# A change to a kernel

A Trainium2 kernel in Tile for eight cores. Each change is traced through the code before it is run; then its result is given, and at the end why.

## The inputs

From the reference program:

~~~python
D_MODEL = 1024
BATCH = 1
SEQ = 256
DEPTH = 2
HEAD_DIM = 64
RET_HEADS = 4
RET_DIM = RET_HEADS * HEAD_DIM
SSD_HEADS = 8
SSD_HEAD_DIM = 64
SSD_INNER = SSD_HEADS * SSD_HEAD_DIM
SSD_GROUPS = 2
SSD_STATE = 64
SSD_CONV = 4
SSD_CONV_DIM = SSD_INNER + 2 * SSD_GROUPS * SSD_STATE
SB_HEADS = 4
SB_DIM = SB_HEADS * HEAD_DIM
D_MIX = RET_DIM + SSD_INNER + SB_DIM
IN_SPLITS = (RET_DIM, RET_DIM, RET_DIM, RET_DIM, SSD_INNER, SSD_CONV_DIM, SSD_HEADS, SB_DIM, SB_DIM, SB_DIM)
D_IN = 4 * RET_DIM + SSD_INNER + SSD_CONV_DIM + SSD_HEADS + 3 * SB_DIM
CHUNK = 128
Q_BLOCK = 128
D_FF = 3584
N_EXPERTS = 8
TOP_K = 2
ROPE_BASE = 10000.0
EPS = 1e-6
N_DENSE = (DEPTH + 1) // 2
N_MOE = DEPTH // 2
kernel_name = 'hybrid_retention_ssd_stickbreaking_moe'
_drawn_inputs = setup_float32
def setup_float32(seed: int = 0) -> dict:
    key = jax.random.key(0)
    ks = jax.random.split(key, 20)
    f32 = jnp.float32
    nrm = lambda k, shape, fan: jax.random.normal(k, shape, f32) * (fan ** -0.5)
    gain = lambda k, shape: 1.0 + 0.02 * jax.random.normal(k, shape, f32)
    dt = jnp.exp(jax.random.uniform(ks[6], (DEPTH, SSD_HEADS), f32) * (math.log(0.1) - math.log(0.001)) + math.log(0.001))
    return {
        'x': jax.random.normal(ks[0], (BATCH, SEQ, D_MODEL), f32),
        'norm1_w': gain(ks[1], (DEPTH, D_MODEL)),
        'w_in': nrm(ks[2], (DEPTH, D_MODEL, D_IN), D_MODEL),
        'ret_norm_w': gain(ks[3], (DEPTH, RET_DIM)),
        'ssd_conv_w': nrm(ks[4], (DEPTH, SSD_CONV, SSD_CONV_DIM), SSD_CONV),
        'ssd_conv_b': 0.01 * jax.random.normal(ks[5], (DEPTH, SSD_CONV_DIM), f32),
        'ssd_dt_bias': dt + jnp.log(-jnp.expm1(-dt)),
        'ssd_a_log': jnp.log(jax.random.uniform(ks[7], (DEPTH, SSD_HEADS), f32, 1.0, 16.0)),
        'ssd_d': gain(ks[8], (DEPTH, SSD_HEADS)),
        'ssd_norm_w': gain(ks[9], (DEPTH, SSD_INNER)),
        'w_out': nrm(ks[10], (DEPTH, D_MIX, D_MODEL), D_MIX),
        'norm2_w': gain(ks[11], (DEPTH, D_MODEL)),
        'ffn_w_gate': nrm(ks[12], (N_DENSE, D_MODEL, D_FF), D_MODEL),
        'ffn_w_up': nrm(ks[13], (N_DENSE, D_MODEL, D_FF), D_MODEL),
        'ffn_w_down': nrm(ks[14], (N_DENSE, D_FF, D_MODEL), D_FF),
        'moe_router': nrm(ks[15], (N_MOE, D_MODEL, N_EXPERTS), D_MODEL),
        'moe_w_gate': nrm(ks[16], (N_MOE, N_EXPERTS, D_MODEL, D_FF), D_MODEL),
        'moe_w_up': nrm(ks[17], (N_MOE, N_EXPERTS, D_MODEL, D_FF), D_MODEL),
        'moe_w_down': nrm(ks[18], (N_MOE, N_EXPERTS, D_FF, D_MODEL), D_FF),
        'final_norm_w': gain(ks[19], (D_MODEL,)),
    }
def setup_float32(seed=0):
    import zlib
    import numpy as np
    out = dict(_drawn_inputs(seed))
    spreads = {}
    factors = {'ret_norm_w': 3.046, 'ssd_conv_b': 3.13, 'ssd_d': 3.156, 'final_norm_w': 2.837}
    for name, (base, spread) in spreads.items():
        noise = np.random.default_rng([zlib.crc32(name.encode()), seed]).standard_normal(out[name].shape)
        drawn = base * np.exp(spread * noise) if base else spread * noise
        out[name] = jnp.asarray(drawn.astype(out[name].dtype))
    for name, factor in factors.items():
        out[name] = (out[name] * factor).astype(out[name].dtype)
    return out
def setup_inputs():
    return {k: jnp.asarray(v).astype(jnp.bfloat16) for k, v in setup_float32(0).items()}
~~~

## The kernel

This version passes the check below. Parts that the changes do not touch are left out, as marked.

~~~python
import ml_dtypes
import numpy as np
import concourse.bass as bass
from concourse import mybir
AF = mybir.ActivationFunctionType
OP = mybir.AluOpType
AX = mybir.AxisListType
BF = mybir.dt.bfloat16
F32 = mybir.dt.float32
I32 = mybir.dt.int32
EIGHT = ("core_a", "core_b", "hbm")
EPS = 1e-6
NEG = -1e30
CAP = 128
NBUF = 14
EXPLN = "natural_log_exp_and_others"
SILU = "silu_and_others"
def input_shard_spec():
    return {
        "norm2_w": (None, EIGHT),
        "ret_norm_w": (None, ("core_a", "core_b")),
        "ssd_dt_bias": (None, EIGHT),
# ... lines 23 to 60 left out
def kernel(tc, ins, outs):
# ... lines 62 to 71 left out
    with tc.sbuf_pool(name="cst", bufs=1) as cst, tc.sbuf_pool(name="wbig", bufs=1) as wb, \
            tc.sbuf_pool(name="wk", bufs=1) as wk, tc.psum_pool(name="ps", bufs=1) as pp:
        TAGS = {"A": 4, "B": 2, "C": 1, "W": 1}
        cyc = [0]
        def ps(cols=512, dt=F32, tag=None):
            if tag is None:
                tag = "AAAABBC"[cyc[0] % 7]
                cyc[0] += 1
            return pp.tile([128, cols], dt, name="ps" + tag, tag=tag, bufs=TAGS[tag])
        def wt(shape, dt, name, tag=None, bufs=1):
            return wk.tile(shape, dt, name=name, tag=tag or name, bufs=bufs)
        def cs(shape, dt, name, tag=None):
            return cst.tile(shape, dt, name=name, tag=tag or name, bufs=1)
        def PRE(name):
            tc.keep_in_program_order(nc.scalar.preload_act_table_set(name))
# ... lines 87 to 96 left out
        WD = [[], []]
        trig = cs([128, 256], F32, "trig")
        half_ = 2312 * blk + 64 * hq
        def load_win(l):
            src = w_in[l].rearrange("(k p) e -> p k e", p=128)
            wa = wb.tile([128, 2, 8, 256], BF, name=f"wa_{l}", tag="wbuf", bufs=NBUF)
            wc = wb.tile([128, 4096], BF, name=f"wc_{l}", tag="wbuf", bufs=NBUF)
# ... lines 104 to 107 left out
            def ld(dst, src_):
                rec(e.dma_start(out=dst, in_=src_))
# ... lines 110 to 124 left out
            for a in (128, 0):
                nc.gpsimd.tensor_copy(wqk[:, :, a + 64:a + 96], wqk[:, :, a + 32:a + 64])
                nc.gpsimd.tensor_copy(wqk[:, :, a + 96:a + 128], wqk[:, :, a:a + 32])
            return w1, wqk, wv
        st_ = cs([64, 128], BF, "st_")
        nc.gpsimd.memset(st_[:], 0.0)
        cvw, cvb = ins["ssd_conv_w"], ins["ssd_conv_b"]
        sc_b = cs([128, 3, 2], BF, "sc_b")
        for k, nm in enumerate(("ssd_dt_bias", "ssd_a_log", "ssd_d")):
            nc.gpsimd.dma_start(out=sc_b[:, k, :], in_=ins[nm][:, :].rearrange("l o -> (l o)").partition_broadcast(128))
        CV = ((64, 23, 64 * pid), (0, 23, 640 + 64 * grp), (0, 13, 512 + 64 * grp))
        for (c0, r0, off) in CV:
            nc.gpsimd.dma_start(out=st_[r0 + 8:r0 + 10, c0:c0 + 64], in_=cvb[:, bass.ds(off, 64)])
        W = [load_win(0)]
        ident = cs([128, 128], F32, "ident")
        identb, iotab = idb[:, 0:128], idb[:, 128:256]
        ownb, lgam, dbias, kscale, rneg, vmean = pct[:, 0:8], pct[:, 8:9], pct[:, 9:10], pct[:, 10:11], pct[:, 11:12], pct[:, 13:14]
        nones = cs([128, 128], BF, "nones")
        nc.gpsimd.memset(nones[:], -1.0)
        onesb = cs([128, 128], BF, "onesb")
        nc.gpsimd.memset(onesb[:], 1.0)
        epsb = cs([128, 1], F32, "epsb")
        nc.vector.memset(epsb[:], EPS)
# ... lines 148 to 153 left out
        WOD = [[], []]
        def load_wout(l):
            wo = cs([128, 8, 128], BF, f"wo_{l}")
            s = ins["w_out"][l]
            WOD[l].append(nc.sync.dma_start(out=wo[64:128, :, :], in_=s[256:768, :].rearrange("(r p) d -> p r d", p=64)))
            WOD[l].append(nc.sync.dma_start(out=wo[0:64, 0:4, :], in_=s[0:256, :].rearrange("(r p) d -> p r d", p=64)))
            WOD[l].append(nc.sync.dma_start(out=wo[0:64, 4:8, :], in_=s[768:1024, :].rearrange("(r p) d -> p r d", p=64)))
            return wo
        def load_gu(tag, src, cols):
            t = wb.tile([128, 8, 512], BF, name=tag, tag="wbuf", bufs=NBUF)
            s = src.rearrange("(k p) f -> p k f", p=128)
            for hf in range(2):
                PF.append(nc.sync.dma_start(out=t[:, 4 * hf:4 * hf + 4, 0:cols], in_=s[:, 4 * hf:4 * hf + 4, 0:cols]))
            return t
        def load_dn(src, rows):
            t = wb.tile([128, 4, 1024], BF, name="wd", tag="wbuf", bufs=NBUF)
            nf = rows // 128
            for hf in range(2):
                a, b = 2 * hf, min(2 * hf + 2, nf)
                if b > a:
                    PF.append(nc.sync.dma_start(out=t[:, a:b, :], in_=src[a * 128:b * 128, :].rearrange("(f p) d -> p f d", p=128)))
            if rows % 128:
                PF.append(nc.sync.dma_start(out=t[0:rows % 128, nf, :], in_=src[nf * 128:rows, :]))
            return t
# ... lines 178 to 182 left out
        WO = [load_wout(0)]
        PF = []
        FG = load_gu("wg", ins["ffn_w_gate"][0], 448)
        nc.sync.dma_start(out=FG[:, :, 448:512], in_=ins["ffn_w_up"][0].rearrange("(k p) f -> p k f", p=128)[:, :, 384:448])
        FU = load_gu("wu", ins["ffn_w_up"][0], 384)
        FD0 = len(PF)
        FD = load_dn(ins["ffn_w_down"][0], 448)
        FD1 = len(PF)
        WO.append(load_wout(1))
        MG, MU, MD = [], [], []
# ... lines 193 to 205 left out
        SYNC = mybir.DependencyInfo(mybir.DependencyClass.Sync, mybir.DependencyReason.DATA)
        nxt = [FD1]
        def gate(dmas, ins_):
            for d in dmas:
                tc.add_manual_dep(d.ins, ins_.ins.name, SYNC, reason="load window")
        def window(n, ins_):
            gate(PF[nxt[0]:nxt[0] + n], ins_)
            nxt[0] += n
        pw = ps(tag="W")
        wmt = cs([128, 512], BF, "wmt")
        nc.vector.memset(wmt[:], 0.0)
        def warm(n):
            for _ in range(n):
                i = nc.tensor.matmul(pw[:, 0:512], lhsT=identb, rhs=wmt[:], start=True, stop=True)
                tc.keep_in_program_order(i)
        def pow_rstd(out, in_):
            nc.scalar.activation(out, in_, AF.Ln, bias=epsb[0:out.shape[0], :])
            nc.scalar.activation(out, out, AF.Exp, scale=-0.5)
        def bcast(rstd, n, tag, ptag=None):
            p = ps(tag=ptag)
            for i in range(n):
                nc.tensor.matmul(p[:, i * 128:(i + 1) * 128], lhsT=rstd[:, i:i + 1].to_broadcast([128, 128]),
                                 rhs=ident[:], start=True, stop=True)
            sb = wt([128, n * 128], F32, tag)
            nc.scalar.copy(sb[:], p[:, 0:n * 128])
            return sb
        def sigm(e, x):
            nc.scalar.activation(e, x, AF.Exp, scale=-1.0)
            nc.scalar.activation(e, e, AF.Ln, bias=1.0)
            nc.scalar.activation(e, e, AF.Exp, scale=-1.0)
        S1, S2 = [], []
        for l in range(2):
# ... lines 238 to 242 left out
        def exchange(out_t, in_t, a2a=False):
            kw = {"rearrange": "R p S f -> S p R f"} if a2a else {"repeat": "R p f -> S p R f"}
            xn_[0] += 1
            with tc.collective(replica_groups=G8, shared_outs=[out_t], sems=1, stream=f"x{xn_[0]}") as cc:
                (r,) = cc.sems
                inc = cc.remote_dma_broadcast_einops(out_t, in_t, remote_sem=r, **kw)
                cc.wait_inc(r, inc, acquire=[out_t])
        def stats(gat, c0, n):
            v = gat[:, :, c0:c0 + 4].bitcast(F32)
            ss = wt([128, 2], F32, f"ss{n}")
            nc.vector.tensor_reduce(out=ss[:], in_=v.rearrange("p r b -> p b r"), op=OP.add, axis=AX.X)
            rs = wt([128, 2], F32, f"rs{n}")
            pow_rstd(rs[:], ss[:])
            return rs
        def ssq_pay(sq, scale_col, lo, hi, dst, ptag=None):
            p = ps(tag=ptag)
            for b in range(2):
                nc.tensor.matmul(p[:, b:b + 1], lhsT=sq[lo:hi, b * 128:(b + 1) * 128], rhs=scale_col[lo:hi, :], start=True, stop=True)
            return nc.vector.tensor_copy(dst, p[:, 0:2])
        rs0 = wt([128, 2], F32, "rs0")
        ms0 = wt([128, 2], F32, "ms0")
        junk = wt([128, 1024], BF, "junk", "J2")
        n1f = cs([128, 8], F32, "n1f")
        xT0 = wt([128, 8, 260], BF, "xT0", "E2")
        with tc.manual_schedule(engines={mybir.EngineType.PE, mybir.EngineType.DVE, mybir.EngineType.Activation}):
            for _ in range(8):
                nc.tensor.matmul(pw[:, 0:512], lhsT=wmt[:, 0:128], rhs=wmt[:], start=True, stop=True)
            pn1 = ps(1024, BF)
            nc.tensor.transpose(pn1[:, 0:8], stn[:, :], identb[0:8, 0:8])
            nc.vector.tensor_copy(n1f[:], pn1[:, 0:8])
            nc.scalar.activation(junk[:], xtok[:, 0, :], AF.Square, scale=1.0 / 32, accum_out=ms0[:, 0:1])
            nc.scalar.activation(junk[:], xtok[:, 1, :], AF.Square, scale=1.0 / 32, accum_out=ms0[:, 1:2])
            for k in (0, 1, 2, 6, 3, 4, 7, 5):
                p = ps(1024, BF)
                for b in range(2):
                    nc.tensor.transpose(p[:, b * 128:(b + 1) * 128], xtok[:, b, k * 128:(k + 1) * 128], identb)
                if k < 6:
                    nc.vector.tensor_scalar(out=xT0[:, k, 0:256], in0=p[:, 0:256], scalar1=n1f[:, k:k + 1], scalar2=None, op0=OP.mult)
                else:
                    nc.scalar.mul(xT0[:, k, 0:256], p[:, 0:256], n1f[:, k:k + 1])
            for _ in range(4):
                nc.tensor.matmul(pw[:, 0:512], lhsT=identb, rhs=wmt[:], start=True, stop=True)
            pow_rstd(rs0[:], ms0[:])
            nc.scalar.copy(ident[:], identb)
        pidx = cs([128, 1], F32, "pidx")
        iota = cs([128, 128], F32, "iota")
        far = wt([128, 256], F32, "far", "t0")
        dec = cs([128, 384], F32, "dec")
        dbias2 = pct[:, 12:13]
        triu2b = cs([128, 256], BF, "triu2b")
        triub = triu2b[:, 0:128]
        lowb = cs([128, 128], BF, "lowb")
        lnegb = cs([128, 128], BF, "lnegb")
        striub = cs([128, 128], BF, "striub")
        negtri = cs([128, 128], BF, "negtri")
        sbm = cs([128, 384], BF, "sbm")
        kkm = cs([128, 128], F32, "kkm")
        ee = cs([128, 512], F32, "ee")
        def cmp(e, out, op, mul=1.0):
            e.tensor_scalar(out=out, in0=iota[:], scalar1=pidx[:, 0:1], scalar2=mul, op0=op, op1=OP.mult)
        nc.vector.tensor_copy(pidx[:], idb[:, 256:257])
        nc.vector.tensor_copy(iota[:], iotab)
        nc.vector.tensor_scalar(out=triu2b[:].rearrange("p (q t) -> p q t", q=2), in0=iota[:].rearrange("p (o t) -> p o t", o=1).to_broadcast([128, 2, 128]),
                                scalar1=pidx[:, 0:1], scalar2=None, op0=OP.is_ge)
        cmp(nc.vector, lowb[:], OP.is_lt)
        cmp(nc.vector, lnegb[:], OP.is_lt, NEG)
        kkh = cs([128, 64], BF, "kkh")
        nc.vector.tensor_tensor(out=kkh[:], in0=identb[:, 0:64], in1=identb[:, 64:128], op=OP.add)
        nc.vector.tensor_scalar(out=kkm[:].rearrange("p (q t) -> p q t", q=2), in0=kkh[:].rearrange("p (o t) -> p o t", o=1).to_broadcast([128, 2, 64]),
                                scalar1=kscale, scalar2=None, op0=OP.mult)
        cmp(nc.gpsimd, far[:, 0:128], OP.is_lt, 1e30)
        nc.gpsimd.tensor_scalar(out=far[:, 128:256], in0=iota[:], scalar1=pidx[:, 0:1], scalar2=128.0, op0=OP.subtract, op1=OP.add)
        nc.gpsimd.tensor_tensor(out=far[:, 0:128], in0=far[:, 0:128], in1=far[:, 128:256], op=OP.add)
        cmp(nc.gpsimd, sbm[:, 0:128], OP.is_le, NEG)
        nc.gpsimd.tensor_scalar(out=sbm[:, 0:128], in0=sbm[:, 0:128], scalar1=rneg, scalar2=None, op0=OP.min)
        nc.gpsimd.tensor_scalar(out=sbm[:, 128:256], in0=iota[:], scalar1=0.0, scalar2=rneg, op0=OP.mult, op1=OP.add)
        nc.gpsimd.tensor_copy(sbm[:, 256:384], sbm[:, 0:128])
        nc.gpsimd.memset(ee[64:128, 256:512], 0.0)
        cmp(nc.gpsimd, negtri[:], OP.is_le, -1.0)
        def decay():
            nc.scalar.activation(dec[:, 0:128], far[:, 0:128], AF.Exp, scale=lgam, bias=dbias2[:, 0:1])
            nc.scalar.activation(dec[:, 128:256], far[:, 128:256], AF.Exp, scale=lgam, bias=dbias)
            nc.gpsimd.tensor_copy(dec[:, 256:384], dec[:, 0:128])
            cmp(nc.gpsimd, striub[:], OP.is_gt)
        prm = cs([128, 64], F32, "prm")
        prl = cs([128, 5], F32, "prl")
        n1o, n2o, hw = prl[:, 0:1], prl[:, 1:3], prl[:, 3:5]
        sc = cs([128, 3, 2], F32, "sc")
        aneg = cs([128, 2], F32, "aneg")
        ncb1 = cs([128, 2, 2], F32, "ncb1")
        xres = wt([128, 256], F32, "xres")
        dg1 = [cs([64, 4, 64], BF, f"dg1_{l}") for l in range(2)]
        dg2 = [cs([128, 4, 128], BF, f"dg2_{l}") for l in range(2)]
        dgd = [cs([128, 64], BF, f"dgd_{l}") for l in range(2)]
        def conv_rows():
            pprm = ps(1024, BF, tag="B")
            nc.tensor.transpose(pprm[:, 0:64], st_[:, :], identb[0:64, 0:64])
            nc.vector.tensor_copy(prm[:], pprm[:, 0:64])
            for k in range(4):
                nc.vector.tensor_scalar(out=dg1[0][:, k, :], in0=identb[0:64, 0:64], scalar1=prm[0:64, 13 + k:14 + k], scalar2=None, op0=OP.mult)
        def conv_diag():
            for k in range(4):
                nc.scalar.mul(dg2[0][:, k, :], identb, prm[:, 23 + k:24 + k])
        def conv_rest():
            nc.vector.tensor_scalar(out=dgd[0][64:128, :], in0=identb[64:128, 64:128], scalar1=sc[64:128, 2, 0:1], scalar2=None, op0=OP.mult)
            nc.vector.tensor_scalar(out=ncb1[:, 0, :], in0=prm[:, 21:23], scalar1=-1.0, scalar2=None, op0=OP.mult)
            nc.vector.tensor_scalar(out=ncb1[:, 1, :], in0=prm[:, 31:33], scalar1=-1.0, scalar2=None, op0=OP.mult)
        def own_x():
            for b in range(2):
                nc.tensor.matmul(pw[:, 128 + b * 128:256 + b * 128], lhsT=xtok[:, b, bass.ds(128 * pid, 128)], rhs=identb, start=True, stop=True)
            return nc.scalar.copy, (xres[:], pw[:, 128:384])
        def late_params():
            nc.tensor.matmul(pw[:, 0:5], lhsT=stl[0:5, :], rhs=identb[0:5, 0:5], start=True, stop=True)
        def mixer(l, xT, rs, xres):
            w1, wqk, wv = W[l]
            V, A, T, G = nc.vector, nc.scalar, nc.tensor, nc.gpsimd
            mm = dict(skip_group_check=True)
            def proj(wt_, c0, m=128, tag=None):
                p = ps(tag=tag)
                for k in range(8):
                    T.matmul(p[0:m, 0:256], lhsT=wt_[:, k, c0:c0 + m], rhs=xT[:, k, 0:256], start=(k == 0), stop=(k == 7))
                return p
            s2, s1 = S2[l], S1[l]
            zr = wt([128, 256], F32, "zr")
            dtr = wt([128, 2], F32, "dtr")
            dtm = wt([128, 2], F32, "dtm")
            dt_ = wt([128, 2], F32, "dt_")
            a_ = wt([128, 2], F32, "a_")
# ... lines 371 to 375 left out
            lt = wt([128, 384], F32, "lt")
            trb = wt([128, 256], F32, "trb")
            kb = wt([128, 256], F32, "kb")
            qa = wt([128, 256], F32, "qa")
            kk = wt([128, 256], F32, "kk")
            st = wt([128, 384], F32, "st")
            e2, e1 = ee[:, 0:256], ee[0:64, 256:512]
            ez = wt([128, 256], F32, "ez")
            cx = wt([128, 256], BF, "cx")
            bs = wt([64, 256], BF, "bs")
            xdt = wt([128, 2, 64], BF, "xdt")
            mt = wt([128, 384], BF, "mt")
            gy = wt([128, 256], F32, "gy")
            sqs = wt([128, 256], BF, "sqs")
            zm = wt([128, 384], F32, "zm")
            sp = wt([128, 384], BF, "sp")
# ... lines 392 to 397 left out
            pay = pay32[:].bitcast(BF)
            b2, b1 = prm[:, 31 + l:32 + l], prm[0:64, 21 + l:22 + l]
            def scores(p, start):
                T.matmul(p[:, 0:256], lhsT=kk[:, 0:128], rhs=qa[:], start=start, stop=True, **mm)
                T.matmul(p[:, 256:384], lhsT=kk[:, 128:256], rhs=qa[:, 128:256], start=False, stop=True, **mm)
            def weigh(p, v, w, lo=0, first=True):
                T.matmul(p[lo:lo + 64, 0:256], lhsT=v[:, 0, :], rhs=w[:, 0:256], start=first, stop=False, **mm)
                T.matmul(p[lo:lo + 64, 128:256], lhsT=v[:, 1, :], rhs=w[:, 256:384], start=False, stop=True, **mm)
            with tc.manual_schedule(engines={mybir.EngineType.PE, mybir.EngineType.DVE, mybir.EngineType.Activation}):
                pv = ps(tag="C")
                for b in range(2):
                    for k in range(8):
                        T.matmul(pv[:, b * 65:(b + 1) * 65], lhsT=xT[:, k, b * 128:(b + 1) * 128], rhs=wv[:, k, 0:65], start=(k == 0), stop=(k == 7))
                if l == 0:
                    conv_rows()
                    conv_diag()
                pvv = pv[:, 0:130].rearrange("p (b c) -> p b c", b=2)
                V.tensor_tensor(out=dtr[:], in0=pvv[:, :, 64], in1=rs[:], op=OP.mult)
                if l == 0:
                    V.tensor_copy(sc[:], sc_b[:])
                    A.activation(aneg[:], sc[:, 1, :], AF.Exp)
                    V.tensor_scalar(out=aneg[:], in0=aneg[:], scalar1=-1.0, scalar2=None, op0=OP.mult)
                V.tensor_scalar(out=dtr[:], in0=dtr[:], scalar1=sc[:, 0, l:l + 1], scalar2=None, op0=OP.add)
                V.scalar_tensor_tensor(out=dtm[:], in0=dtr[:], scalar=-1.0, in1=dtr[:], op0=OP.mult, op1=OP.min)
                A.activation(dtm[:], dtm[:], AF.Exp)
                A.activation(dtm[:], dtm[:], AF.Ln, bias=1.0)
                if l:
                    rb = bcast(rs, 2, "rb", "A")
                g2 = proj(w1, 128, tag="A")
                if l == 0:
                    rb = bcast(rs, 2, "rb", "A")
                V.tensor_reduce(out=vm[:], in_=pvv[:, :, 0:64], op=OP.add, axis=AX.X)
                V.tensor_scalar(out=vm[:], in0=vm[:], scalar1=vmean, scalar2=None, op0=OP.mult)
                V.scalar_tensor_tensor(out=dt_[:], in0=dtr[:], scalar=0.0, in1=dtm[:], op0=OP.max, op1=OP.add)
                V.tensor_scalar(out=a_[:], in0=dt_[:], scalar1=aneg[:, l:l + 1], scalar2=None, op0=OP.mult)
                V.tensor_copy(ah[:, 0, :], a_[:])
                V.tensor_tensor(out=ah[:, 1, :], in0=a_[:], in1=ah[:, 0, :], op=OP.subtract)
                g1 = proj(wv, 128, 64, tag="A")
                V.tensor_tensor(out=s2[:, 3:259], in0=g2[:, 0:256], in1=rb[:], op=OP.mult)
                V.tensor_tensor(out=s1[:, 3:259], in0=g1[0:64, 0:256], in1=rb[0:64, :], op=OP.mult)
                pa = ps(tag="B")
                T.matmul(pa[:, 0:128], lhsT=identb, rhs=lnegb[:], start=True, stop=False, **mm)
                T.matmul(pa[:, 256:384], lhsT=identb, rhs=lnegb[:], start=False, stop=False, **mm)
                for q in range(2):
                    T.matmul(pa[:, 0:128], lhsT=ah[:, q, 0:1].to_broadcast([128, 128]), rhs=triub, start=False, stop=(q == 1), **mm)
                    T.matmul(pa[:, 128:384], lhsT=ah[:, q, 1:2].to_broadcast([128, 128]), rhs=triu2b[:], start=False, stop=(q == 1), **mm)
                    T.matmul(pa[:, 384:386], lhsT=triub, rhs=ah[:, q, :], start=False, stop=(q == 1), **mm)
                    T.matmul(pa[:, 386:387], lhsT=lowb[:], rhs=ah[:, q, 0:1], start=False, stop=(q == 1), **mm)
                V.tensor_scalar(out=nacs[:, 0:2], in0=pa[:, 384:386], scalar1=-1.0, scalar2=None, op0=OP.mult)
                V.tensor_copy(nacs[:, 2:3], pa[:, 386:387])
                A.activation(lt[:, 0:128], pa[:, 0:128], AF.Exp, bias=nacs[:, 0:1])
                A.activation(lt[:, 128:256], pa[:, 128:256], AF.Exp, bias=nacs[:, 2:3])
                A.activation(lt[:, 256:384], pa[:, 256:384], AF.Exp, bias=nacs[:, 1:2])
                if l == 0:
                    conv_rest()
                pc2 = ps(tag="B")
                for k in range(4):
                    T.matmul(pc2[:, 0:256], lhsT=dg2[l][:, k, :], rhs=s2[:, k:k + 256], start=(k == 0), stop=(k == 3))
                for k in range(4):
                    T.matmul(pc2[0:64, 256:512], lhsT=dg1[l][:, k, :], rhs=s1[:, k:k + 256], start=(k == 0), stop=(k == 3))
                g5 = proj(wqk, 128, tag="A")
                V.tensor_tensor(out=trb[:], in0=trig[:], in1=rb[:], op=OP.mult)
                V.tensor_tensor(out=kb[:], in0=g5[:, 0:256], in1=trig[:], op=OP.mult)
                for b in range(2):
                    V.tensor_scalar(out=vc[:, b, :], in0=pvv[:, b, 0:64], scalar1=vm[:, b:b + 1], scalar2=rs[:, b:b + 1], op0=OP.subtract, op1=OP.mult)
                G.tensor_copy(bv[:], vc[:])
                A.activation(e2, pc2[:, 0:256], AF.Exp, scale=-1.0, bias=ncb1[:, 1, l:l + 1])
                A.activation(e1, pc2[0:64, 256:512], AF.Exp, scale=-1.0, bias=ncb1[0:64, 0, l:l + 1])
                A.activation(ee[:], ee[:], AF.Ln, bias=1.0)
                A.activation(ee[:], ee[:], AF.Exp, scale=-1.0)
                g3 = proj(wqk, 0, tag="A")
                pk = ps(tag="A")
                T.matmul(pk[:, 0:256], lhsT=kkm[:], rhs=kb[:], start=True, stop=True)
                gz = proj(w1, 0, tag="A")
                if l == 0:
                    late_params()
                V.scalar_tensor_tensor(out=cx[:], in0=pc2[:, 0:256], scalar=b2, in1=e2, op0=OP.add, op1=OP.mult)
                V.tensor_tensor(out=kk[:], in0=pk[:, 0:256], in1=rb[:], op=OP.mult)
                V.tensor_tensor(out=qa[:], in0=g3[:, 0:256], in1=trb[:], op=OP.mult)
                V.tensor_tensor(out=zr[:], in0=gz[:, 0:256], in1=rb[:], op=OP.mult)
                V.scalar_tensor_tensor(out=bs[:], in0=pc2[0:64, 256:512], scalar=b1, in1=e1, op0=OP.add, op1=OP.mult)
                pz = ps(tag="C")
                scores(pz, True)
                px = ps(1024, BF, tag="B")
                for b in range(2):
                    T.transpose(px[:, b * 64:(b + 1) * 64], cx[64:128, b * 128:(b + 1) * 128], identb[64:128, 64:128])
                pcb = ps(tag="B")
                T.matmul(pcb[:, 0:256], lhsT=bs[:, 0:128], rhs=cx[0:64, :], start=True, stop=True)
                T.matmul(pcb[:, 256:384], lhsT=bs[:, 128:256], rhs=cx[0:64, 128:256], start=True, stop=True)
                if l == 0:
                    decay()
                    V.tensor_copy(prl[:], pw[:, 0:5])
                A.activation(ez[:], zr[:], AF.Exp, scale=-1.0)
                A.activation(ez[:], ez[:], AF.Ln, bias=1.0)
                V.tensor_tensor(out=zp[:], in0=pz[:, 0:384], in1=sbm[:], op=OP.add)
                A.activation(zm[:], zp[:], AF.Abs)
                A.activation(zm[:], zm[:], AF.Exp, scale=-1.0)
                A.activation(zm[:], zm[:], AF.Ln, bias=1.0)
                A.activation(ez[:], ez[:], AF.Exp, scale=-1.0)
                V.tensor_tensor(out=st[:], in0=pz[:, 0:384], in1=dec[:], op=OP.mult)
                V.tensor_tensor(out=xdt[:], in0=px[:, 0:128].rearrange("p (b c) -> p b c", b=2), in1=dt_[:].rearrange("p (b o) -> p b o", o=1).to_broadcast([128, 2, 64]), op=OP.mult)
                V.tensor_tensor(out=mt[:], in0=pcb[:, 0:384], in1=lt[:], op=OP.mult)
                V.scalar_tensor_tensor(out=sp[:], in0=zp[:], scalar=0.0, in1=zm[:], op0=OP.max, op1=OP.add)
                V.tensor_tensor(out=ez[:], in0=ez[:], in1=zr[:], op=OP.mult)
                T.matmul(pz[:, 0:384], lhsT=identb, rhs=sbm[:], start=False, stop=True, **mm)
                pr = ps(tag="A")
                weigh(pr, vc, st)
                A.activation(sqr[:], pr[0:64, 0:256], AF.Square)
                py = ps(tag="A")
                T.matmul(py[64:128, 0:256], lhsT=dgd[l][64:128, :], rhs=cx[64:128, :], start=True, stop=False, **mm)
                weigh(py, xdt, mt, 64, False)
                pvr = ps(tag="A")
                T.matmul(pvr[0:64, 0:256], lhsT=j64[:], rhs=sqr[:], start=True, stop=True)
                T.matmul(pz[:, 0:384], lhsT=negtri[:], rhs=sp[:], start=False, stop=True, **mm)
                T.matmul(pz[:, 128:256], lhsT=nones[:], rhs=sp[:, 256:384], start=False, stop=True, **mm)
                V.tensor_tensor(out=gy[64:128, :], in0=py[64:128, 0:256], in1=ez[64:128, :], op=OP.mult)
                A.activation(rr[:], pvr[0:64, 0:256], AF.Ln, bias=epsb[0:64, :])
                A.activation(ww[:], pz[:, 0:384], AF.Exp)
                A.activation(rr[:], rr[:], AF.Exp, scale=-0.5)
                A.activation(sqs[64:128, :], gy[64:128, :], AF.Square)
                G.tensor_scalar(out=pay[64:128, 0:256], in0=gy[64:128, :], scalar1=hw[64:128, l:l + 1], scalar2=None, op0=OP.mult)
                V.scalar_tensor_tensor(out=gr[:], in0=ez[0:64, :], scalar=hw[0:64, l:l + 1], in1=pr[0:64, 0:256], op0=OP.mult, op1=OP.mult)
                V.tensor_tensor(out=gr[:], in0=gr[:], in1=rr[:], op=OP.mult)
                po = ps(tag="B")
                weigh(po, bv, ww)
                if l == 0:
                    cp, args = own_x()
                    cp(*args)
                ssq_pay(sqs, s256, 64, 128, pay[:, 256:260].bitcast(F32), "B")
                rin = V.tensor_tensor(out=pay[0:64, 0:256], in0=gr[:], in1=po[0:64, 0:256], op=OP.add)
            if l == 0:
                for d in rare:
                    gate([d], rin)
                gate(WOD[1], rin)
            warm(7)
            window(3 if l == 0 else 4, rin)
            mg32 = wt([128, 8, 130], F32, f"mg{l}", "E1" if l else "E0")
            exchange(mg32[:], pay32[:])
            mg = mg32[:].bitcast(BF)
            sv = mg[:, :, 256:260].bitcast(F32)
            gs = wt([128, 4], F32, "gs")
            wo = WO[l]
            t0 = wt([128, 256], F32, "t0")
            t1 = wt([128, 256], F32, "t1")
            xn = wt([128, 256], F32, f"xmix{l}")
            with tc.manual_schedule(engines={mybir.EngineType.PE, mybir.EngineType.DVE, mybir.EngineType.Activation}):
                pp2, p0, p1, gb = ps(tag="A"), ps(tag="A"), ps(tag="A"), ps(tag="A")
                T.matmul(pp2[:, 0:256], lhsT=ident[:], rhs=xres[:], start=True, stop=False)
                for g in range(2):
                    V.tensor_reduce(out=gs[:, 2 * g:2 * g + 2], in_=sv[:, 4 * g:4 * g + 4, :].rearrange("p r b -> p b r"), op=OP.add, axis=AX.X)
                pow_rstd(gs[:], gs[:])
                for r in range(4):
# ... lines 550 to 554 left out
                for i in range(4):
                    T.matmul(gb[:, i * 128:(i + 1) * 128], lhsT=gs[:, i:i + 1].to_broadcast([128, 128]), rhs=ident[:], start=True, stop=True)
                A.copy(t0[:], p0[:, 0:256])
                A.copy(t1[:], p1[:, 0:256])
                V.tensor_tensor(out=t0[:], in0=t0[:], in1=gb[:, 0:256], op=OP.mult)
                V.tensor_tensor(out=t1[:], in0=t1[:], in1=gb[:, 256:512], op=OP.mult)
                V.tensor_tensor(out=t0[:], in0=t0[:], in1=t1[:], op=OP.add)
                V.tensor_tensor(out=xn[:], in0=pp2[:, 0:256], in1=t0[:], op=OP.add)
            return xn
        sent = []
        def send_x(x, wcol, n):
            pay32 = wt([128, 130], F32, f"payx{n}")
            pay = pay32[:].bitcast(BF)
            sq = wt([128, 256], BF, "sqx")
            nc.scalar.activation(sq[:], x[:], AF.Square)
            nc.vector.tensor_scalar(out=pay[:, 0:256], in0=x[:], scalar1=wcol, scalar2=None, op0=OP.mult)
            rin = ssq_pay(sq, s1024, 0, 128, pay[:, 256:260].bitcast(F32))
            sent.append(rin)
            if n == 1:
                gate(WD[1], rin)
                window(3, rin)
            else:
                window(10, rin)
            warm(9 if n == 1 else 6)
            g32 = wt([128, 8, 130], F32, f"gx{n}", "E0" if n == 2 else "E1")
            exchange(g32[:], pay32[:])
            return g32[:].bitcast(BF)
        x1 = mixer(0, xT0, rs0, xres)
        h1 = send_x(x1, n2o[:, 0:1], 1)
        late = [nc.gpsimd.tensor_scalar(out=dg2[1][:, k, :], in0=identb, scalar1=prm[:, 27 + k:28 + k], scalar2=None, op0=OP.mult) for k in range(4)]
        late += [nc.gpsimd.tensor_scalar(out=dg1[1][:, k, :], in0=identb[0:64, 0:64], scalar1=prm[0:64, 17 + k:18 + k], scalar2=None, op0=OP.mult) for k in range(4)]
        late.append(nc.gpsimd.tensor_scalar(out=dgd[1][64:128, :], in0=identb[64:128, 64:128], scalar1=sc[64:128, 2, 1:2], scalar2=None, op0=OP.mult))
        late.append(nc.gpsimd.tensor_scalar(out=rtr[:], in0=rt_b[:], scalar1=n2o[:, 1:2], scalar2=None, op0=OP.mult))
        for i in late:
            gate([i], sent[0])
        act = wt([128, 4, 256], BF, "act0", "J2")
        rb1 = wt([128, 256], F32, "rb")
        with tc.manual_schedule(engines={mybir.EngineType.PE, mybir.EngineType.DVE, mybir.EngineType.Activation}):
            pd = [ps(tag="A") for _ in range(4)]
            rs1 = stats(h1, 256, 1)
            nc.scalar.preload_act_table_set(SILU)
            def ffn_up(j, tag):
# ... lines 597 to 600 left out
                if j == 3:
                    pb = ps(tag="B")
                    for i in range(2):
                        nc.tensor.matmul(pb[:, i * 128:(i + 1) * 128], lhsT=rs1[:, i:i + 1].to_broadcast([128, 128]), rhs=ident[:], start=True, stop=True)
                    nc.vector.tensor_copy(rb1[:], pb[:, 0:256])
                else:
# ... lines 607 to 613 left out
            def ffn_down(j):
                m = 128 if j < 3 else 64
                for d in range(8):
                    nc.tensor.matmul(pd[d // 2][:, (d % 2) * 256:(d % 2) * 256 + 256], lhsT=FD[0:m, j, d * 128:(d + 1) * 128], rhs=act[0:m, j, :],
                                     start=(j == 3 and d % 2 == 0), stop=(j == 2), skip_group_check=True)
# ... lines 619 to 626 left out
        for q in range(4):
            dst = fpay[:, 2 * q:2 * q + 2, :]
            src = pd[q][:, :].rearrange("p (a t) -> p a t", a=2)
            if q % 2:
                rin = nc.vector.tensor_copy(dst, src)
            else:
                nc.scalar.copy(dst, src)
        window(2, rin)
        warm(8)
        frec = wt([128, 8, 256], BF, "frec", "E2")
# ... lines 637 to 642 left out
        nc.vector.tensor_tensor(out=x2[:], in0=pf[:, 0:256], in1=rb1[:], op=OP.mult)
        nc.vector.tensor_tensor(out=x2[:], in0=x2[:], in1=x1[:], op=OP.add)
        h2 = send_x(x2, n1o, 2)
        rs2 = stats(h2, 256, 2)
        x3 = mixer(1, h2, rs2, x2)
        sq = wt([128, 256], BF, "sqx")
        nc.scalar.activation(sq[:], x3[:], AF.Square)
        mpay32 = wt([128, 146], F32, "mpay")
        mpay = mpay32[:].bitcast(BF)
# ... lines 652 to 659 left out
        nc.vector.tensor_tensor(out=mpay[:, 0:256].rearrange("p (b d) -> p b d", b=2), in0=pt[:, 0:256].rearrange("p (b d) -> p b d", b=2),
                                in1=n2row[:].rearrange("p (o d) -> p o d", o=1).to_broadcast([128, 2, 128]), op=OP.mult)
        rin = nc.scalar.copy(mpay[:, 256:292].bitcast(F32), pl[:, 0:18])
        window(len(PF), rin)
        x3t = wt([128, 256], F32, "x3t")
        nc.scalar.copy(x3t[:], pt[:, 0:256])
        yT = [ps(tag="A"), ps(tag="A")]
        pg = [ps(tag="A"), ps(tag="A")]
# ... lines 668 to 673 left out
        V, A, T, G = nc.vector, nc.scalar, nc.tensor, nc.gpsimd
# ... lines 675 to 693 left out
        with tc.manual_schedule(engines={mybir.EngineType.PE, mybir.EngineType.DVE, mybir.EngineType.Activation}):
            pq = ps(tag="C")
            for _ in range(6):
                T.matmul(pw[:, 0:512], lhsT=identb, rhs=wmt[:], start=True, stop=True)
            V.tensor_reduce(out=st18[:], in_=mgx[:, :, 256:292].bitcast(F32).rearrange("p r c -> p c r"), op=OP.add, axis=AX.X)
            pow_rstd(rs3[:], st18[:, 0:2])
            for b in range(2):
                V.max(out=top[:, b, :], in_=lgr[:, b, :])
            V.tensor_tensor(out=pro[:], in0=lgr, in1=ownb.rearrange("p (o e) -> p o e", o=1).to_broadcast([128, 2, 8]), op=OP.mult)
            V.tensor_reduce(out=le[:], in_=pro[:], op=OP.add, axis=AX.X)
            V.tensor_tensor(out=msko[:], in0=le[:], in1=top[:, :, 1], op=OP.is_ge)
            A.mul(hn[:, 0, 0:6], mgx[:, 0:6, 0:128], rs3[:, 0:1])
# ... lines 706 to 710 left out
            T.matmul(pq[:, 2:3], lhsT=onesb[:], rhs=msko[:, 1:2], start=False, stop=True)
            V.tensor_tensor(out=mskb[:], in0=lgr, in1=top[:, :, 1:2].to_broadcast([128, 2, 8]), op=OP.is_ge)
            V.scalar_tensor_tensor(out=poso[:], in0=pq[:, 0:2], scalar=1.0, in1=msko[:], op0=OP.add, op1=OP.mult)
            V.tensor_scalar(out=cnt[:], in0=pq[:, 2:3], scalar1=float(CAP), scalar2=32.0, op0=OP.min, op1=OP.max)
            for b in range(2):
# ... lines 716 to 725 left out
            for q in range(2):
# ... lines 727 to 730 left out
                for z in range(2):
# ... lines 732 to 736 left out
                    else:
                        V.tensor_copy(dst, src)
            V.scalar_tensor_tensor(out=posb[:], in0=pq[:, 16:32].rearrange("p (b e) -> p b e", b=2), scalar=1.0, in1=mskb[:], op0=OP.add, op1=OP.mult)
            V.tensor_reduce(out=cmx[:], in_=pq[:, 32:40], op=OP.max, axis=AX.X)
            V.tensor_tensor(out=g2_[:], in0=top[:, :, 1], in1=top[:, :, 0], op=OP.subtract)
            V.tensor_tensor(out=le[:], in0=le[:], in1=top[:, :, 0], op=OP.subtract)
            V.tensor_tensor(out=le[:], in0=le[:], in1=rs3[:], op=OP.mult)
            V.tensor_tensor(out=g2_[:], in0=g2_[:], in1=rs3[:], op=OP.mult)
            A.activation(ge[:], le[:], AF.Exp)
            A.activation(g2_[:], g2_[:], AF.Exp)
            A.preload_act_table_set(SILU)
            V.tensor_scalar(out=g2_[:], in0=g2_[:], scalar1=1.0, scalar2=None, op0=OP.add)
            V.reciprocal(g2_[:], g2_[:])
            V.tensor_tensor(out=ge[:], in0=ge[:], in1=g2_[:], op=OP.mult)
            V.tensor_copy(geh[:, 0, :], ge[:])
            V.tensor_tensor(out=geh[:, 1, :], in0=ge[:], in1=geh[:, 0, :], op=OP.subtract)
        S = wt([128, 8, 256], BF, "S")
        def gate_up(c):
            for (pt_, wt_) in ((pg[c % 2], MG[c]), (pu[c % 2], MU[c])):
                for j in range(4):
                    for k in range(8):
                        nc.tensor.matmul(pt_[:, j * CAP:(j + 1) * CAP].shape_from_register(sr), lhsT=wt_[:, k, j * 128:(j + 1) * 128],
                                         rhs=hg[:, k, :].shape_from_register(sr), start=(k == 0), stop=(k == 7))
            ma = wt([128, 512], F32, "ma", bufs=2)
            am = wt([128, 4, CAP], BF, "am", bufs=3)
            nc.scalar.activation(ma[:], pg[c % 2][:], AF.Silu)
            nc.vector.tensor_tensor(out=am[:].rearrange("p j s -> p (j s)"), in0=pu[c % 2][:], in1=ma[:], op=OP.mult)
            return am
        def down(c, am):
            jd = [(j, d) for j in range(4) for d in range(8)] if c < 6 else [(j, d) for d in range(8) for j in range(4)]
            for j, d in jd:
                    nc.tensor.matmul(yT[d // 4][:, (d % 4) * CAP:(d % 4 + 1) * CAP].shape_from_register(sr), lhsT=MD[c][:, j, d * 128:(d + 1) * 128],
                                     rhs=am[:, j, :].shape_from_register(sr), start=(c == 0 and j == 0 and d % 4 == 0), stop=(c == 6 and j == 3), skip_group_check=True)
        def build_s(q):
            p = ps(tag="C")
            for e in range(2):
                for b in range(2):
                    nc.tensor.matmul(p[:, (2 * e + b) * 128:(2 * e + b + 1) * 128], lhsT=posb[:, b, 2 * q + e:2 * q + e + 1].to_broadcast([128, 128]),
                                     rhs=identb, start=True, stop=True)
            nc.vector.tensor_scalar(out=S[:, 2 * q:2 * q + 2, :].rearrange("p e t -> p (e t)"), in0=p[:], scalar1=pidx[:, 0:1], scalar2=None, op0=OP.is_equal)
        def second_pass():
            pos2 = wt([128, 2], F32, "pos2")
            nc.vector.tensor_scalar(out=pos2[:], in0=poso[:], scalar1=-float(CAP), scalar2=None, op0=OP.add)
            oh2 = wt([128, 2, CAP], BF, "oh")
            for b in range(2):
# ... lines 782 to 784 left out
                p = ps(tag="C")
# ... lines 786 to 788 left out
            p = ps(tag="C")
# ... lines 790 to 797 left out
            with tc.For_i(0, 3584, 512) as f0:
                wg = wb.tile([128, 8, 512], BF, name="wg", tag="wbuf", bufs=NBUF)
                wu = wb.tile([128, 8, 512], BF, name="wu", tag="wbuf", bufs=NBUF)
                wd = wb.tile([128, 4, 1024], BF, name="wd", tag="wbuf", bufs=NBUF)
# ... lines 802 to 814 left out
                y2 = [ps(tag="A"), ps(tag="A")]
# ... lines 816 to 819 left out
                for hf in range(2):
                    v = yac[:, hf * 512:(hf + 1) * 512]
                    nc.vector.tensor_tensor(out=v, in0=v, in1=y2[hf][:], op=OP.add)
            yTs2 = wt([128, 8, CAP], BF, "yTs", "J2")
            ypay2 = wt([128, 8, 128], BF, "ypay", "gb")
# ... lines 825 to 835 left out
                p = ps(tag="C")
# ... lines 837 to 843 left out
            p = ps(tag="C")
# ... lines 845 to 854 left out
                pgs = ps(tag="C")
# ... lines 856 to 895 left out
        def send_y():
            for b in range(2):
                nc.scalar.activation(junk2[:], x4[:, b * 128:(b + 1) * 128], AF.Square, scale=1.0 / 32, accum_out=ms4[:, b:b + 1])
                nc.vector.tensor_tensor(out=epay[:, b * 128:(b + 1) * 128], in0=x4[:, b * 128:(b + 1) * 128], in1=fnw[:], op=OP.mult)
            nc.vector.tensor_copy(epay[:, 256:260].bitcast(F32), ms4[:])
            exchange(eg32[:], epay32[:])
# ... lines 902 to 915 left out
~~~

## The check

Each version is built for the chip and then run in the instruction-level simulator with its race detector on. The run must end, and the outputs must be finite and agree with the reference within bounds. A version can fail by a data race, a semaphore race, a deadlock, NaN or inf, wrong values, a read of memory that it has not written, or a refusal by the build. The simulator fills memory that was never written with NaN and refuses most reads of bytes that still belong to an earlier tile. Tile gives a tile its slot at its first write; tiles of one tag take their slots in the order in which the code first writes them, while other ready work may be reordered; a deadlock over slots is found when the kernel is built. The race detector takes semaphore waits and drains, with what follows from them, as order. Queue order serves between TensorE's matmuls and transposes, except in the row-tile case below; on another engine it does not order a compute instruction's write after an earlier compute instruction's read, whatever the distance. It also counts as data races, when nothing orders them, two engines on one PSUM bank and 32-partition quadrant, reads included; two matmuls from different row tiles of one tiling mode into one bank and quadrant; and two Pool instructions in which different Q7 cores both read or both write the same 16 partitions, the cores being counted from each operand's start partition. A wait on an engine's compute instruction covers its earlier compute instructions. Most reads of SBUF or PSUM bytes last written under another tensor's name are refused, padding included.

## Change 1, to the kernel above

~~~diff
--- before.py
+++ after.py
@@ -259,6 +259,8 @@
             for b in range(2):
                 nc.tensor.matmul(p[:, b:b + 1], lhsT=sq[lo:hi, b * 128:(b + 1) * 128], rhs=scale_col[lo:hi, :], start=True, stop=True)
             return nc.vector.tensor_copy(dst, p[:, 0:2])
+        sc = cs([128, 3, 2], F32, "sc")
+        aneg = cs([128, 2], F32, "aneg")
         rs0 = wt([128, 2], F32, "rs0")
         ms0 = wt([128, 2], F32, "ms0")
         junk = wt([128, 1024], BF, "junk", "J2")
@@ -284,6 +286,8 @@
                 nc.tensor.matmul(pw[:, 0:512], lhsT=identb, rhs=wmt[:], start=True, stop=True)
             pow_rstd(rs0[:], ms0[:])
             nc.scalar.copy(ident[:], identb)
+            nc.vector.tensor_copy(sc[:], sc_b[:])
+            nc.scalar.activation(aneg[:], sc[:, 1, :], AF.Exp)
         pidx = cs([128, 1], F32, "pidx")
         iota = cs([128, 128], F32, "iota")
         far = wt([128, 256], F32, "far", "t0")
@@ -308,7 +312,7 @@
         cmp(nc.vector, lnegb[:], OP.is_lt, NEG)
         kkh = cs([128, 64], BF, "kkh")
         nc.vector.tensor_tensor(out=kkh[:], in0=identb[:, 0:64], in1=identb[:, 64:128], op=OP.add)
-        nc.vector.tensor_scalar(out=kkm[:].rearrange("p (q t) -> p q t", q=2), in0=kkh[:].rearrange("p (o t) -> p o t", o=1).to_broadcast([128, 2, 64]),
+        nc.gpsimd.tensor_scalar(out=kkm[:].rearrange("p (q t) -> p q t", q=2), in0=kkh[:].rearrange("p (o t) -> p o t", o=1).to_broadcast([128, 2, 64]),
                                 scalar1=kscale, scalar2=None, op0=OP.mult)
         cmp(nc.gpsimd, far[:, 0:128], OP.is_lt, 1e30)
         nc.gpsimd.tensor_scalar(out=far[:, 128:256], in0=iota[:], scalar1=pidx[:, 0:1], scalar2=128.0, op0=OP.subtract, op1=OP.add)
@@ -327,8 +331,6 @@
         prm = cs([128, 64], F32, "prm")
         prl = cs([128, 5], F32, "prl")
         n1o, n2o, hw = prl[:, 0:1], prl[:, 1:3], prl[:, 3:5]
-        sc = cs([128, 3, 2], F32, "sc")
-        aneg = cs([128, 2], F32, "aneg")
         ncb1 = cs([128, 2, 2], F32, "ncb1")
         xres = wt([128, 256], F32, "xres")
         dg1 = [cs([64, 4, 64], BF, f"dg1_{l}") for l in range(2)]
@@ -408,24 +410,22 @@
                 for b in range(2):
                     for k in range(8):
                         T.matmul(pv[:, b * 65:(b + 1) * 65], lhsT=xT[:, k, b * 128:(b + 1) * 128], rhs=wv[:, k, 0:65], start=(k == 0), stop=(k == 7))
-                if l == 0:
-                    conv_rows()
-                    conv_diag()
                 pvv = pv[:, 0:130].rearrange("p (b c) -> p b c", b=2)
                 V.tensor_tensor(out=dtr[:], in0=pvv[:, :, 64], in1=rs[:], op=OP.mult)
                 if l == 0:
-                    V.tensor_copy(sc[:], sc_b[:])
-                    A.activation(aneg[:], sc[:, 1, :], AF.Exp)
                     V.tensor_scalar(out=aneg[:], in0=aneg[:], scalar1=-1.0, scalar2=None, op0=OP.mult)
                 V.tensor_scalar(out=dtr[:], in0=dtr[:], scalar1=sc[:, 0, l:l + 1], scalar2=None, op0=OP.add)
                 V.scalar_tensor_tensor(out=dtm[:], in0=dtr[:], scalar=-1.0, in1=dtr[:], op0=OP.mult, op1=OP.min)
-                A.activation(dtm[:], dtm[:], AF.Exp)
-                A.activation(dtm[:], dtm[:], AF.Ln, bias=1.0)
                 if l:
                     rb = bcast(rs, 2, "rb", "A")
                 g2 = proj(w1, 128, tag="A")
                 if l == 0:
                     rb = bcast(rs, 2, "rb", "A")
+                    conv_rows()
+                A.activation(dtm[:], dtm[:], AF.Exp)
+                A.activation(dtm[:], dtm[:], AF.Ln, bias=1.0)
+                if l == 0:
+                    conv_diag()
                 V.tensor_reduce(out=vm[:], in_=pvv[:, :, 0:64], op=OP.add, axis=AX.X)
                 V.tensor_scalar(out=vm[:], in0=vm[:], scalar1=vmean, scalar2=None, op0=OP.mult)
                 V.scalar_tensor_tensor(out=dt_[:], in0=dtr[:], scalar=0.0, in1=dtm[:], op0=OP.max, op1=OP.add)
@@ -468,16 +468,15 @@
                 g3 = proj(wqk, 0, tag="A")
                 pk = ps(tag="A")
                 T.matmul(pk[:, 0:256], lhsT=kkm[:], rhs=kb[:], start=True, stop=True)
+                V.tensor_tensor(out=kk[:], in0=pk[:, 0:256], in1=rb[:], op=OP.mult)
+                V.tensor_tensor(out=qa[:], in0=g3[:, 0:256], in1=trb[:], op=OP.mult)
+                V.scalar_tensor_tensor(out=cx[:], in0=pc2[:, 0:256], scalar=b2, in1=e2, op0=OP.add, op1=OP.mult)
+                V.scalar_tensor_tensor(out=bs[:], in0=pc2[0:64, 256:512], scalar=b1, in1=e1, op0=OP.add, op1=OP.mult)
+                pz = ps(tag="C")
+                scores(pz, True)
                 gz = proj(w1, 0, tag="A")
                 if l == 0:
                     late_params()
-                V.scalar_tensor_tensor(out=cx[:], in0=pc2[:, 0:256], scalar=b2, in1=e2, op0=OP.add, op1=OP.mult)
-                V.tensor_tensor(out=kk[:], in0=pk[:, 0:256], in1=rb[:], op=OP.mult)
-                V.tensor_tensor(out=qa[:], in0=g3[:, 0:256], in1=trb[:], op=OP.mult)
-                V.tensor_tensor(out=zr[:], in0=gz[:, 0:256], in1=rb[:], op=OP.mult)
-                V.scalar_tensor_tensor(out=bs[:], in0=pc2[0:64, 256:512], scalar=b1, in1=e1, op0=OP.add, op1=OP.mult)
-                pz = ps(tag="C")
-                scores(pz, True)
                 px = ps(1024, BF, tag="B")
                 for b in range(2):
                     T.transpose(px[:, b * 64:(b + 1) * 64], cx[64:128, b * 128:(b + 1) * 128], identb[64:128, 64:128])
@@ -487,14 +486,15 @@
                 if l == 0:
                     decay()
                     V.tensor_copy(prl[:], pw[:, 0:5])
-                A.activation(ez[:], zr[:], AF.Exp, scale=-1.0)
-                A.activation(ez[:], ez[:], AF.Ln, bias=1.0)
                 V.tensor_tensor(out=zp[:], in0=pz[:, 0:384], in1=sbm[:], op=OP.add)
+                V.tensor_tensor(out=st[:], in0=pz[:, 0:384], in1=dec[:], op=OP.mult)
+                V.tensor_tensor(out=zr[:], in0=gz[:, 0:256], in1=rb[:], op=OP.mult)
                 A.activation(zm[:], zp[:], AF.Abs)
                 A.activation(zm[:], zm[:], AF.Exp, scale=-1.0)
                 A.activation(zm[:], zm[:], AF.Ln, bias=1.0)
+                A.activation(ez[:], zr[:], AF.Exp, scale=-1.0)
+                A.activation(ez[:], ez[:], AF.Ln, bias=1.0)
                 A.activation(ez[:], ez[:], AF.Exp, scale=-1.0)
-                V.tensor_tensor(out=st[:], in0=pz[:, 0:384], in1=dec[:], op=OP.mult)
                 V.tensor_tensor(out=xdt[:], in0=px[:, 0:128].rearrange("p (b c) -> p b c", b=2), in1=dt_[:].rearrange("p (b o) -> p b o", o=1).to_broadcast([128, 2, 64]), op=OP.mult)
                 V.tensor_tensor(out=mt[:], in0=pcb[:, 0:384], in1=lt[:], op=OP.mult)
                 V.scalar_tensor_tensor(out=sp[:], in0=zp[:], scalar=0.0, in1=zm[:], op0=OP.max, op1=OP.add)
@@ -511,10 +511,10 @@
                 T.matmul(pz[:, 0:384], lhsT=negtri[:], rhs=sp[:], start=False, stop=True, **mm)
                 T.matmul(pz[:, 128:256], lhsT=nones[:], rhs=sp[:, 256:384], start=False, stop=True, **mm)
                 V.tensor_tensor(out=gy[64:128, :], in0=py[64:128, 0:256], in1=ez[64:128, :], op=OP.mult)
+                V.tensor_tensor(out=sqs[64:128, :], in0=gy[64:128, :], in1=gy[64:128, :], op=OP.mult)
                 A.activation(rr[:], pvr[0:64, 0:256], AF.Ln, bias=epsb[0:64, :])
                 A.activation(ww[:], pz[:, 0:384], AF.Exp)
                 A.activation(rr[:], rr[:], AF.Exp, scale=-0.5)
-                A.activation(sqs[64:128, :], gy[64:128, :], AF.Square)
                 G.tensor_scalar(out=pay[64:128, 0:256], in0=gy[64:128, :], scalar1=hw[64:128, l:l + 1], scalar2=None, op0=OP.mult)
                 V.scalar_tensor_tensor(out=gr[:], in0=ez[0:64, :], scalar=hw[0:64, l:l + 1], in1=pr[0:64, 0:256], op0=OP.mult, op1=OP.mult)
                 V.tensor_tensor(out=gr[:], in0=gr[:], in1=rr[:], op=OP.mult)
@@ -528,7 +528,6 @@
             if l == 0:
                 for d in rare:
                     gate([d], rin)
-                gate(WOD[1], rin)
             warm(7)
             window(3 if l == 0 else 4, rin)
             mg32 = wt([128, 8, 130], F32, f"mg{l}", "E1" if l else "E0")
@@ -571,6 +570,7 @@
             rin = ssq_pay(sq, s1024, 0, 128, pay[:, 256:260].bitcast(F32))
             sent.append(rin)
             if n == 1:
+                gate(WOD[1], rin)
                 gate(WD[1], rin)
                 window(3, rin)
             else:
~~~

### Trace

1. Hunks, in order.
 - `sc`, `aneg` are allocated earlier, in `cst`, same shapes.
 - The first manual block gains a DVE copy `sc <- sc_b` and an ACT `Exp` into `aneg`.
 - `kkm` moves from DVE to Pool.
 - The old allocations of `sc`, `aneg` go.
 - In the mixer, `conv_rows` (tag B, DVE) and `conv_diag` (ACT) move behind `g2` and `rb`; the `dtm` Exp/Ln move behind `rb`.
 - `kk`, `qa`, `cx`, `bs`, `pz` (tag C) and `scores` move ahead of `gz`.
 - `st` and `zr` are reordered on DVE; the `ez` Exp/Ln come after those of `zm`.
 - `sqs` is squared on DVE instead of ACT.
 - `gate(WOD[1], rin)` moves from mixer 0 to `send_x` with n = 1.

2. Who writes `sc_b` before the new copy? The loop over `("ssd_dt_bias", "ssd_a_log", "ssd_d")` writes `sc_b[:, k, :]` for k = 0, 1, 2, all six columns under that name, in code above. `sc[:, 1, :]` then feeds `aneg`, and the only negation remains under `if l == 0`. So l = 0 negates both columns once and l = 1 reads `aneg[:, 1:2]` negative. `conv_rest` and `late` read `sc` later. Closed.

3. Is `kkm` legal on Pool? `kkh`, `kkm` and `kscale` (a column of `pct`) are SBUF; Pool already takes `rneg` of the same tile as a scalar. All operands start at partition 0, so core k serves its own 16 partitions in each. `kkh` comes from DVE and `kkm` goes to PE, and both are tile accesses that Tile puts semaphores on. Closed.

4. Can the moved `conv_rows` form a cycle among the in-order engines? At l = 0:
 - PE: `pv`, `g2`, `rb` matmuls, `st_` transpose, `g1`.
 - DVE: `dtr`, `aneg`, `dtr`, `dtm`, `prm`, `dg1` x4, `vm`, `dt_`.
 - ACT: `rb` copy, `dtm` Exp, Ln, `dg2` x4.
 `prm` waits for the transpose, which waits on no mixer DVE result. ACT's `dtm` waits for a DVE operation ahead of `prm`. `dt_` waits for the Ln, which stands ahead of `dg2`. `dg2` waits for `prm`. No edge turns back. At l = 1, ACT copies `rb`, then does `dtm`; `rb` needs only `rs` and `ident`.
 Tag B at l = 0 is written `pprm`, `pa`, `pc2`, `px`, `pcb`, then `po` and the tile of `ssq_pay`: `pc2` needs `pprm`'s bank, freed by the `prm` copy. Closed.

5. Can early `pz` starve for the single C bank? Its predecessor `pv` is last read by `vc`, both `b`, which DVE issues before `kk`. PE reaches `scores` after `pk`; `scores` needs `kk` and `qa`, needing `pk`, `g3`, `rb`, `trb`, all earlier. `cx` and `bs` wait for `e2`, `e1` from ACT, which need `pc2`, `ncb1` and, as the Ln and Exp read all of `ee`, Pool's memset of `ee[64:128, 256:512]`, far above. No cycle.

6. Tag A runs `g2`, `rb` (reversed at l = 1), `g1`, `g5`, `g3`, `pk`, `gz`, `pr`, `py`, `pvr`. `gz` is the seventh; a bank is free from `g1`, whose reader `s1` is long past. `gz` is now held until `zr`, after `zp` and `st`; `zp` needs `scores`, ahead of `gz` on PE. `pr`, `py`, `pvr` find the banks of `g5`, `g3`, `pk`. In tag B, `px` takes `pa`'s bank after the three `lt` activations, and `pcb` takes `pc2`'s after `cx` and `bs`, both ahead. Closed.

7. Does `st` placed before `zr` block? It reads `dec`, written by `decay()`, whose two ACT operations precede `zm` on ACT and whose Pool copy needs only them. `zm` waits for `zp`; `ez` waits for `zr`; neither is needed by `st` or `zr`. `sp` needs `zm`, ahead of `ez`. The PE write `rhs=sbm[:], start=False` into `pz` comes after both DVE reads of that bank, and the dependency on the tile orders it. Closed.

8. Does `sqs` keep its value and rows? `gy[64:128, :]` times itself, both inputs in one quadrant, into `sqs[64:128, :]`, exactly what `ssq_pay(sqs, s256, 64, 128, ...)` reads. DVE accepts SBUF operands here. Tile orders the write of `gy` before the read.

9. Could the later `WOD[1]` gate deadlock? Its DMAs now wait for the `ssq_pay` copy of `send_x` 1, which needs x1 and hence `WO[0]`, not `WO[1]`. `wo_1` has its own `cst` tag, so no `wbuf` slot waits on it. `WO[1]` is first read in mixer 1, after `send_x` 2. MG loads queued behind it on SP would merely start later; their printed readers are in the expert phase. `FG`, `FU`, `FD` stand ahead in code. Which queue the exchange uses is not printed (lines 193 to 205 are also left out), but nothing shown forces it behind `WOD[1]`.

10. No fault stands. The riskiest new access is `scores` into the C bank before `gz`, closed by `vc` being `pv`'s last reader ahead of `kk`; the residual risk is SP ordering around the later gate. The forecast is a pass.

Verdict before the run: it passes the check (chance of passing: 88 in 100).

### Result

The version passed the check.

## Why change 1 passed

A near version read memory that it had not written, or went out of bounds:

~~~text
concourse.bass_interp.WorkerFailure: Worker process crashed during simulation: 1 (exit code 1), 2 (exit code 1), 3 (exit code 1), 4 (exit code 1), 5 (exit code 1), 6 (exit code 1), 7 (exit code 1), 8 (exit code 1)
Worker 1 raised RuntimeError: Attempt to read data for sbuf tensor zr_388 (id: 90) accessed memory that's uninitialized
(The other workers' errors are in this exception's `raised`, and on stderr.)
~~~

From that version to this one:

~~~diff
--- before.py
+++ after.py
@@ -488,4 +488,6 @@
                     V.tensor_copy(prl[:], pw[:, 0:5])
                 V.tensor_tensor(out=zp[:], in0=pz[:, 0:384], in1=sbm[:], op=OP.add)
+                V.tensor_tensor(out=st[:], in0=pz[:, 0:384], in1=dec[:], op=OP.mult)
+                V.tensor_tensor(out=zr[:], in0=gz[:, 0:256], in1=rb[:], op=OP.mult)
                 A.activation(zm[:], zp[:], AF.Abs)
                 A.activation(zm[:], zm[:], AF.Exp, scale=-1.0)
@@ -494,6 +496,4 @@
                 A.activation(ez[:], ez[:], AF.Ln, bias=1.0)
                 A.activation(ez[:], ez[:], AF.Exp, scale=-1.0)
-                V.tensor_tensor(out=st[:], in0=pz[:, 0:384], in1=dec[:], op=OP.mult)
-                V.tensor_tensor(out=zr[:], in0=gz[:, 0:256], in1=rb[:], op=OP.mult)
                 V.tensor_tensor(out=xdt[:], in0=px[:, 0:128].rearrange("p (b c) -> p b c", b=2), in1=dt_[:].rearrange("p (b o) -> p b o", o=1).to_broadcast([128, 2, 64]), op=OP.mult)
                 V.tensor_tensor(out=mt[:], in0=pcb[:, 0:384], in1=lt[:], op=OP.mult)
~~~

The change could most easily have broken at the `ez` chain. The mixer now runs `A.activation(ez[:], zr[:], AF.Exp, scale=-1.0)` after the `zm` activations, and `zr` has lost its old place among the DVE operations before `scores`. What keeps it right is that `V.tensor_tensor(out=zr[:], in0=gz[:, 0:256], in1=rb[:], op=OP.mult)` stands, in code order, above that activation.

The near version had the `st` and `zr` lines below the last `ez` activation. Its run stopped with all eight workers crashed; worker 1's error, the only one printed, says that a read of `zr_388` "accessed memory that's uninitialized". The first reader of `zr` in the code is the `ez` Exp. Tile tracks dependencies through the tile's access history as the code is traced, so a reader traced before the writer gets no wait on it. Moving the two lines up makes the write earlier and gives the read its producer.

The `st` line moved with it; its reader `weigh(pr, vc, st)` is later in either version, so it is not the cause. The deciding rule, write before read in traced order, comes from the code and the message.

On a chip. No chip run of this version is shown, and a pass in the simulator leaves that open.

The trace in hindsight. The forecast was right, but the trace never stated the deciding order. Step 7 came nearest: it says "`ez` waits for `zr`" without noting that this holds only because the `zr` line stands above the `ez` Exp; it asked about blocking, not about first write before first read.

The count in step 6 holds: with four A banks the seventh tile, `gz`, follows the third, `g1`, whose reader is the DVE operation that writes `s1`.

Step 9 left open which queue the exchange uses; the pass settles that the later gate causes no deadlock in this build, and it agrees with steps 4 to 6, which found no cycle.

To carry over. When a change reorders lines in a manually scheduled Tile block, check for each moved first write of a tile that it still stands above the first line that reads that tile.
